# A change to a kernel

A Trainium2 kernel in Tile. Each change is traced through the code before it is run; then its result is given, and at the end why.

## The inputs

From the reference program:

~~~python
D_MODEL = 1024
BATCH = 1
SEQ = 512
DEPTH = 2
POOL_WINDOWS = (2, 4, 8, 16)
POOL_GROUPS = len(POOL_WINDOWS)
POOL_GROUP_DIM = D_MODEL // 8
POOL_DIM = POOL_GROUPS * POOL_GROUP_DIM
POOL_WMAX = max(POOL_WINDOWS)
HEAD_DIM = 64
N_Q_HEADS = D_MODEL // 128
N_KV_HEADS = 2
GQA_GROUP = N_Q_HEADS // N_KV_HEADS
ATTN_DIM = N_Q_HEADS * HEAD_DIM
KV_DIM = N_KV_HEADS * HEAD_DIM
WINDOW = 128
BLOCK = 128
ROPE_THETA = 500000.0
ROT_DIM = HEAD_DIM // 4
N_BRANCHES = 2
IN_DIM = POOL_DIM + ATTN_DIM + 2 * KV_DIM + N_BRANCHES * D_MODEL
D_FF = 2816
EPS = 1e-6
kernel_name = "hybrid_pool_swa_macaron"
_drawn_inputs = setup_inputs
def setup_inputs(seed: int = 0) -> dict:
    key = jax.random.key(seed)
    ks = jax.random.split(key, 17)
    f32 = jnp.float32
    def w(k, shape, fan_in):
        return jax.random.normal(k, shape, f32) * (fan_in ** -0.5)
    def gain(k, shape):
        return 1.0 + 0.05 * jax.random.normal(k, shape, f32)
    L = DEPTH
    return {
        "x": jax.random.normal(ks[0], (BATCH, SEQ, D_MODEL), f32),
        "ln_ffn1": gain(ks[1], (L, D_MODEL)),
        "w_ffn1_gu": w(ks[2], (L, D_MODEL, 2 * D_FF), D_MODEL),
        "w_ffn1_down": w(ks[3], (L, D_FF, D_MODEL), D_FF),
        "ln_mix": gain(ks[4], (L, D_MODEL)),
        "w_in": w(ks[5], (L, D_MODEL, IN_DIM), D_MODEL),
        "pool_w": w(ks[6], (L, POOL_GROUPS, POOL_GROUP_DIM, POOL_GROUP_DIM), POOL_GROUP_DIM),
        "pool_scale": 1.0 + 0.1 * jax.random.normal(ks[7], (L, POOL_DIM), f32),
        "w_pool_branch": w(ks[8], (L, POOL_DIM, D_MODEL), POOL_DIM),
        "q_norm": gain(ks[9], (L, HEAD_DIM)),
        "k_norm": gain(ks[10], (L, HEAD_DIM)),
        "sinks": 0.5 * jax.random.normal(ks[11], (L, N_Q_HEADS), f32),
        "w_attn_branch": w(ks[12], (L, ATTN_DIM, D_MODEL), ATTN_DIM),
        "w_out": w(ks[13], (L, D_MODEL, D_MODEL), D_MODEL),
        "ln_ffn2": gain(ks[14], (L, D_MODEL)),
        "w_ffn2_gu": w(ks[15], (L, D_MODEL, 2 * D_FF), D_MODEL),
        "w_ffn2_down": w(ks[16], (L, D_FF, D_MODEL), D_FF),
    }
def setup_inputs(seed=0):
    import zlib
    import numpy as np
    out = dict(_drawn_inputs(seed))
    spreads = {}
    factors = {'q_norm': 8.0, 'k_norm': 8.0, 'sinks': 49.945}
    for name, (base, spread) in spreads.items():
        noise = np.random.default_rng([zlib.crc32(name.encode()), seed]).standard_normal(out[name].shape)
        drawn = base * np.exp(spread * noise) if base else spread * noise
        out[name] = __import__('jax').numpy.asarray(drawn.astype(out[name].dtype))
    for name, factor in factors.items():
        out[name] = (out[name] * factor).astype(out[name].dtype)
    return out
~~~

## The kernel

This version passes the check below. Lines that stand in the diff are not repeated here, as marked.

~~~python
import numpy as np
import concourse.bass as bass
import concourse.tile as tile
from concourse import mybir
from concourse._compat import with_exitstack
F32 = mybir.dt.float32
F32R = mybir.dt.float32r
I32 = mybir.dt.int32
AF = mybir.ActivationFunctionType
ALU = mybir.AluOpType
AX = mybir.AxisListType
PSUM = bass.MemoryType.PSUM
P = 128
L = 2
S = 512
D = 1024
KT = D // P
FF = 2816
HALF = 11
NH = 2
NB = S // P
HQ = 8
HKV = 2
G = 4
HD = 64
# ... lines 26 to 38 stand in the diff
C_UT = C_LT + P
C_COS = C_UT + P
C_SIN = C_COS + NB * ROT
C_WC = C_SIN + NB * ROT
C_N = C_WC + 4 * 16
def _consts():
    c = np.zeros((P, C_N), np.float32)
    i = np.arange(P)
    c[:, C_ID:C_ID + P] = np.eye(P)
    c[:, C_LQ:C_LQ + P] = i[None, :] <= i[:, None]
    c[:, C_LT:C_LT + P] = i[:, None] <= i[None, :]
    c[:, C_UT:C_UT + P] = i[:, None] > i[None, :]
    inv = np.float32(500000.0) ** (-np.arange(0, ROT, 2, dtype=np.float32) / np.float32(ROT))
    ang = np.arange(S, dtype=np.float32)[:, None] * inv[None, :].astype(np.float32)
    cos, sin = np.cos(ang).astype(np.float32), np.sin(ang).astype(np.float32)
    cc = np.concatenate([cos, cos], 1).reshape(NB, P, ROT).transpose(1, 0, 2)
    ss = np.concatenate([-sin, sin], 1).reshape(NB, P, ROT).transpose(1, 0, 2)
    c[:, C_COS:C_COS + NB * ROT] = cc.reshape(P, -1)
    c[:, C_SIN:C_SIN + NB * ROT] = ss.reshape(P, -1)
    for g, w in enumerate(WIN):
        t = np.arange(16)
        c[:, C_WC + g * 16:C_WC + (g + 1) * 16] = (w / np.minimum(t + 1, w))[None, :]
    return c
class InOrder:
    def __init__(self, tc, engine):
        self.tc, self.engine = tc, engine
    def __getattr__(self, name):
        call = getattr(self.engine, name)
        return lambda *args, **kw: self.tc.keep_in_program_order(call(*args, **kw))
class Engines:
    def __init__(self, tc):
        nc = tc.nc
        self.tensor, self.vector, self.scalar, self.gpsimd, self.sync = (
            InOrder(tc, e) for e in (nc.tensor, nc.vector, nc.scalar, nc.gpsimd, nc.sync)
        )
@with_exitstack
# ... lines 75 to 81 stand in the diff
    vec = cp.tile([P, L, 3 * KT + 4], F32, name="vec")
    row = cp.tile([P, L, 2 * HD + HQ], F32, name="row")
    ones = cp.tile([P, P], F32, name="ones")
    x = xp.tile([P, KT, S], F32, name="x")
    nc.scalar.dma_start(out=vec, in_=vecs)
    nc.gpsimd.dma_start(out=row, in_=rows.rearrange("l n -> (l n)").partition_broadcast(P))
    nc.gpsimd.memset(ones, 1.0)
    nc.scalar.activation(out=sp.tile([P, 1], F32, name="warm"), in_=ones[:, 0:1], func=AF.Silu)
    ident = cst[:, C_ID:C_ID + P]
    def bc(ap, n, where=1):
        return ap.unsqueeze(where).broadcast_to([*ap.shape[:where], n, *ap.shape[where:]])
    def temp(name, dt=F32):
        return tp.tile([P, S], dt, name=name, tag="t")
    def split(hi, lo, src, scale=None):
        if scale is None:
            nc.scalar.copy(out=hi, in_=src)
            nc.vector.tensor_tensor(out=lo, in0=src, in1=hi.bitcast(F32), op=ALU.subtract)
        else:
            nc.scalar.activation(out=hi, in_=src, func=AF.Copy, scale=scale)
            nc.vector.scalar_tensor_tensor(
                out=lo, in0=src, scalar=scale, in1=hi.bitcast(F32), op0=ALU.mult, op1=ALU.subtract
            )
    class Weights:
        def __init__(self):
            self.plan, self.raw, self.done, self.at = [], [], [], 0
# ... lines 107 to 121 stand in the diff
                self.raw.append(wp.tile([P, CH], F32, name="raw"))
                nc.sync.dma_start(out=self.raw[-1][:, :n], in_=src)
        def new(self):
            self.done.append((wp.tile([P, CH], F32R, name="wh"), wp.tile([P, CH], F32R, name="wl")))
            return self.done[-1]
        def prep(self):
            c = len(self.done)
            if c < len(self.plan):
                wh, wl = self.new()
                n = self.plan[c][2]
                split(wh[:, :n], wl[:, :n], self.raw[c][:, :n])
                self.raw[c] = None
                self.load()
        def take(self, kind):
            c = self.at
            self.at += 1
            assert self.plan[c][0] == kind
            return self.done[c]
    W = Weights()
    def term(pt, i, n, wh, wl, ah, al):
# ... lines 142 to 156 stand in the diff
        t = sp.tile(list(v.shape), F32, name="rs_t%d" % v.shape[1])
        nc.vector.tensor_scalar(
            out=y.bitcast(I32), in0=v.bitcast(I32), scalar1=1, scalar2=None, op0=ALU.logical_shift_right
        )
        nc.vector.tensor_scalar(
            out=y.bitcast(I32), in0=y.bitcast(I32), scalar1=-1.0, scalar2=float(0x5F3759DF),
            op0=ALU.mult, op1=ALU.add,
        )
        for _ in range(3):
            nc.vector.tensor_tensor(out=t, in0=y, in1=y, op=ALU.mult)
            nc.vector.scalar_tensor_tensor(out=t, in0=t, scalar=-0.5, in1=v, op0=ALU.mult, op1=ALU.mult)
            nc.vector.scalar_tensor_tensor(out=y, in0=t, scalar=1.5, in1=y, op0=ALU.add, op1=ALU.mult)
    class Norm:
        def __init__(self, gain):
            self.gain = gain
            self.acc = None
        def split(self, k):
            if k == 0:
                self.h = xp.tile([P, KT, S], F32R, name="xgh")
                self.l = xp.tile([P, KT, S], F32R, name="xgl")
            split(self.h[:, k, :], self.l[:, k, :], x[:, k, :], scale=self.gain[:, k:k + 1])
        def square(self, k):
            if self.acc is None:
                self.acc = xp.tile([P, S], F32, name="ssq")
                nc.scalar.activation(out=self.acc, in_=x[:, k, :], func=AF.Square)
            else:
                sq = temp("sq")
                nc.scalar.activation(out=sq, in_=x[:, k, :], func=AF.Square)
                nc.vector.tensor_tensor(out=self.acc, in0=self.acc, in1=sq, op=ALU.add)
        def sums(self):
            pt = pa.tile([P, S], F32, name="pt_tp")
            for b in range(NB):
                nc.tensor.matmul(
                    pt[:, b:b + 1], self.acc[:, b * P:(b + 1) * P], ones[:, 0:1], start=True, stop=True
                )
            v = sp.tile([P, NB], F32, name="rs_v")
            nc.vector.tensor_scalar(
                out=v, in0=pt[:, :NB], scalar1=1.0 / D, scalar2=EPS, op0=ALU.mult, op1=ALU.add
            )
            self.rstd = xp.tile([P, NB], F32, name="rstd")
            rsqrt(self.rstd, v)
            self.diag = tp.tile([P, NB, P], F32, name="diag", tag="t")
            nc.vector.tensor_tensor(
                out=self.diag, in0=bc(ident, NB), in1=bc(self.rstd, P, 2), op=ALU.mult
            )
        def spread(self):
            pr = pa.tile([P, S], F32, name="pt_pv")
# ... lines 204 to 215 stand in the diff
        hid = {}
        def hidden(i, pg, pu):
            g, u = temp("g"), temp("u")
            nc.vector.tensor_tensor(out=g, in0=pg, in1=nm.R, op=ALU.mult)
            nc.scalar.activation(out=g, in_=g, func=AF.Silu)
            nc.vector.tensor_tensor(out=u, in0=pu, in1=nm.R, op=ALU.mult)
            nc.vector.tensor_tensor(out=u, in0=u, in1=g, op=ALU.mult)
            hid[i] = hp.tile([P, S], F32R, name=f"hh{i}"), hp.tile([P, S], F32R, name=f"hl{i}")
# ... lines 224 to 252 stand in the diff
                if h == NH - 1:
                    if nxt is not None:
                        nxt.split(m)
                        nxt.square(m)
                    if last:
                        nc.sync.dma_start(out=out[m * P:(m + 1) * P, :], in_=x[:, m, :])
                W.prep()
    @with_exitstack
    def mix(ctx, l, nm, nxt):
        mp = ctx.enter_context(tc.tile_pool(name="mp", bufs=1))
        rp = ctx.enter_context(tc.tile_pool(name="rp", bufs=RING))
        gains = row[:, l, 0:HD], row[:, l, HD:2 * HD]
        sinks = row[:, l, 2 * HD:]
        qs = [rp.tile([P, HQ, HD], F32, name="q", tag="r") for _ in range(NB)]
        wph, wpl = (rp.tile([P, 4 * P], F32R, name=n, tag="r") for n in ("wph", "wpl"))
        us = [rp.tile([P, S], F32, name="u", tag="r") for _ in WIN]
        kv = mp.tile([P, NB, 4, HD], F32, name="kv")
        qT = mp.tile([P, G, S], F32, name="qT")
        kT = mp.tile([P, S], F32, name="kT")
# ... lines 272 to 280 stand in the diff
                nx = temp("win")
                nc.vector.tensor_copy(out=nx[:, :step], in_=cur[:, :step])
                nc.vector.tensor_tensor(out=nx[:, step:], in0=cur[:, step:], in1=cur[:, :S - step], op=ALU.add)
                cur, step = nx, step * 2
            nc.vector.tensor_tensor(
                out=cur[:, 0:16], in0=cur[:, 0:16], in1=cst[:, C_WC + g * 16:C_WC + (g + 1) * 16], op=ALU.mult
            )
            d = temp("d")
            nc.vector.scalar_tensor_tensor(
                out=d, in0=cur, scalar=1.0 / w, in1=us[g], op0=ALU.mult, op1=ALU.subtract
            )
            dh, dl = temp("dh", F32R), temp("dl", F32R)
            split(dh, dl, d)
# ... lines 294 to 299 stand in the diff
            shape = [*z.shape[:-1], ROT]
            ra = sp.tile(shape, F32, name="ra", tag="ra")
            rb = sp.tile(shape, F32, name="rb", tag="rb")
            nc.vector.tensor_tensor(out=ra, in0=z[..., 0:ROT], in1=cos, op=ALU.mult)
# ... lines 304 to 310 stand in the diff
                nc.scalar.activation(out=sq, in_=qs[b], func=AF.Square)
                nc.vector.tensor_reduce(out=ss[:, b, 0:HQ], in_=sq, axis=AX.X, op=ALU.add)
            sq = tp.tile([P, NB, HKV, HD], F32, name="hsq", tag="t")
            nc.scalar.activation(out=sq, in_=kv[:, :, 0:HKV, :], func=AF.Square)
# ... lines 315 to 345 stand in the diff
            lo = max(b * P - P, 0)
            sc = pa.tile([P, G, 2 * P], F32, name="sc")
            for j in range(G):
                nc.tensor.matmul(
# ... lines 350 to 391 stand in the diff
            if b:
                nc.tensor.matmul(
                    pv[pr, :], kv[:, b - 1, 2 + h, :], p0.rearrange("p j t -> p (j t)"), start=True, stop=False
                )
# ... lines 396 to 425 stand in the diff
                    in_=pts[b // 2][:, (b % 2) * 256:(b % 2 + 1) * 256], func=AF.Copy, scale=nm.rstd[:, b:b + 1],
# ... lines 427 to 513 stand in the diff
        nxt = Norm(gain(l, 1))
        ffn(nm, nxt, False)
        nm, nxt = nxt, Norm(gain(l, 2))
        mix(l, nm, nxt)
        nm, nxt = nxt, (Norm(gain(l + 1, 0)) if l + 1 < L else None)
        ffn(nm, nxt, l + 1 == L)
        nm = nxt
def _tiles(w):
    k, f = w.shape
    return w.reshape(k // P, P, f // P, P).transpose(2, 1, 0, 3)
def _pack(i):
    f32 = lambda a: np.asarray(a, dtype=np.float32)
    i = {k: f32(v) for k, v in i.items()}
    g = {}
    g["xT"] = np.ascontiguousarray(i["x"][0].T)
    g["consts"] = _consts()
    col = lambda v: v.reshape(-1, P).T
    g["vecs"] = np.ascontiguousarray(np.stack([
        np.concatenate([col(i["ln_ffn1"][l]), col(i["ln_mix"][l]), col(i["ln_ffn2"][l]), col(i["pool_scale"][l])], 1)
        for l in range(L)], 1))
    g["rows"] = np.stack([
        np.concatenate([i["q_norm"][l], i["k_norm"][l], i["sinks"][l]])
        for l in range(L)])
    gu, dn = [], []
    for l in range(L):
# ... lines 539 to 548 stand in the diff
        w = i["w_in"][l]
# ... lines 550 to 566 stand in the diff
    return {k: np.ascontiguousarray(v) for k, v in g.items()}
_ORDER = ["xT", "consts", "vecs", "rows", "w_gu", "w_dn", "w_qkv", "w_u", "w_pool", "w_gate", "w_br", "w_out"]
def kernel(**inputs):
    import concourse.bacc as bacc
    from concourse.bass_utils import run_bass_kernel_spmd
    arrays = _pack(inputs)
    nc = bacc.Bacc("TRN2", target_bir_lowering=False, num_devices=1)
    args = [
        nc.dram_tensor(f"in_{n}", arrays[n].shape, mybir.dt.from_np(arrays[n].dtype), kind="ExternalInput").ap()
        for n in _ORDER
    ]
    out = nc.dram_tensor("out_xT", (D, S), F32, kind="ExternalOutput").ap()
    with tile.TileContext(nc) as tc:
        trunk(tc, *args, out)
    r = run_bass_kernel_spmd(nc, [{f"in_{n}": arrays[n] for n in _ORDER}], core_ids=[0])
    return np.ascontiguousarray(r.results[0]["out_xT"].T)[None]
~~~

## The check

Each version is built for the chip and then run in the instruction-level simulator with its race detector on. The run must end, and the outputs must be finite and agree with the reference within bounds. A version can fail by a data race, a semaphore race, a deadlock, NaN or inf, wrong values, a read of memory that it has not written, or a refusal by the build. The simulator fills memory that was never written with NaN and refuses most reads of bytes that still belong to an earlier tile. Tile gives a tile its slot at its first write; tiles of one tag take their slots in the order in which the code first writes them, while other ready work may be reordered; a deadlock over slots is found when the kernel is built.

## Change 1, to the kernel above

~~~diff
--- before.py
+++ after.py
@@ -26,13 +26,16 @@
 ROT = 16
 EPS = 1e-6
 WIN = (2, 4, 8, 16)
-CH = 2048
+CH = 1024
+DN = (6, 5)
 NEG = -1e30
 TB = 6
 RING = 20
-HEADS = (0, 1, 2, 3)
-ATT = ((1, 2, 3, 4), (2, 3, 4, 5), (4, 5, 6, 7), (5, 6, 7, 8), (7, 8, 9, 10), (8, 9, 10, 11), (10, 11, 12, 13), (11, 12, 13, 14))
-POOL = ((0, 1), (3, 4), (6, 7), (9, 10))
+SPREAD = 2
+NORMS = (0,)
+HEADS = ((1, 4, 5), (2, 6, 7), (5, 8, 9), (7, 11, 12))
+ATT = tuple(tuple(6 + 3 * n + d for d in (0, 1, 2, 4, 5, 6, 7)) for n in range(8))
+POOL = ((-3, -2, -1), (-2, -1, 0), (8, 9, 10), (14, 15, 16))
 C_ID = 0
 C_LQ = C_ID + P
 C_LT = C_LQ + P
@@ -75,7 +78,7 @@
 def trunk(ctx, tc, xT, consts, vecs, rows, w_gu, w_dn, w_qkv, w_u, w_pool, w_gate, w_br, w_out, out):
     nc = Engines(tc)
     pool = lambda name, bufs, **kw: ctx.enter_context(tc.tile_pool(name=name, bufs=bufs, **kw))
-    cp, wp, xp = pool("cp", 1), pool("wp", 2), pool("xp", 1)
+    cp, wp, xp = pool("cp", 1), pool("wp", 3), pool("xp", 1)
     tp, sp = pool("tp", TB), pool("sp", 2)
     ps, pa = pool("ps", 4, space=PSUM), pool("pa", 1, space=PSUM)
     cst = cp.tile([P, C_N], F32, name="cst")
@@ -107,15 +110,20 @@
             for l in range(L):
                 for f in range(2):
                     if f == 1:
-                        self.plan += [("u", w_u[l, 0], CH)]
-                        self.plan += [("qkv", w_qkv[l, i], CH) for i in range(3)]
-                        self.plan += [("u", w_u[l, 1], CH)]
-                        self.plan += [("gate", w_gate[l, i], CH) for i in range(8)]
-                        self.plan += [("br", w_br[l, i], CH) for i in range(4)]
-                        self.plan += [("out", w_out[l, i], CH) for i in range(4)]
+                        self.plan += [("u", w_u[l, i], CH) for i in range(2)]
+                        self.plan += [("qkv", w_qkv[l, i], CH) for i in range(6)]
+                        self.plan += [("u", w_u[l, i], CH) for i in range(2, 4)]
+                        self.plan += [("gate", w_gate[l, i], CH) for i in range(2 * KT)]
+                        self.plan += [("br", w_br[l, i], CH) for i in range(KT)]
+                        self.plan += [("out", w_out[l, i], CH) for i in range(KT)]
                     for h in range(NH):
-                        self.plan += [("gu", w_gu[l, f, h * HALF + i], CH) for i in range(HALF)]
-                        self.plan += [("dn", w_dn[l, f, h, m], HALF * P) for m in range(KT)]
+                        for i in range(h * HALF, (h + 1) * HALF):
+                            self.plan += [("gu", w_gu[l, f, i, j], CH) for j in range(2)]
+                        for m in range(KT):
+                            a = 0
+                            for n in DN:
+                                self.plan.append(("dn", w_dn[l, f, h, m, :, a * P:(a + n) * P], n * P))
+                                a += n
         def load(self):
             if len(self.raw) < len(self.plan):
                 _, src, n = self.plan[len(self.raw)]
@@ -142,15 +150,14 @@
         nc.tensor.matmul(pt, wh, ah, start=i == 0, stop=False)
         nc.tensor.matmul(pt, wh, al, start=False, stop=False)
         nc.tensor.matmul(pt, wl, ah, start=False, stop=i == n - 1)
-    def gemm(pt, terms):
+    def gemm(pt, terms, hooks={}):
         for i, t in enumerate(terms):
-            term(pt, i, len(terms), *t)
-    def gemm2(p0, t0, p1, t1, hooks={}):
-        for i, (a, b) in enumerate(zip(t0, t1)):
             if i in hooks:
                 hooks[i]()
-            term(p0, i, len(t0), *a)
-            term(p1, i, len(t1), *b)
+            term(pt, i, len(terms), *t)
+    def pairs(w, acts, base=0):
+        cols = [slice((base + k) * P, (base + k + 1) * P) for k in range(len(acts))]
+        return [(w[0][:, c], w[1][:, c], *a) for c, a in zip(cols, acts)]
     def mm():
         return ps.tile([P, S], F32, name="mm")
     def rsqrt(y, v):
@@ -204,12 +211,8 @@
             nc.tensor.matmul(pr, ones, self.diag.rearrange("p b t -> p (b t)"), start=True, stop=True)
             self.R = xp.tile([P, S], F32, name="R")
             nc.scalar.copy(out=self.R, in_=pr)
-        def terms(self, wh, wl, base):
-            return [
-                (wh[:, base + k * P:base + (k + 1) * P], wl[:, base + k * P:base + (k + 1) * P],
-                 self.h[:, k, :], self.l[:, k, :])
-                for k in range(KT)
-            ]
+        def terms(self, w):
+            return pairs(w, [(self.h[:, k, :], self.l[:, k, :]) for k in range(KT)])
     @with_exitstack
     def ffn(ctx, nm, nxt, last):
         hp = ctx.enter_context(tc.tile_pool(name="hp", bufs=1))
@@ -224,29 +227,42 @@
             split(*hid[i], u)
         for h in range(NH):
             for i in range(HALF):
-                wh, wl = W.take("gu")
-                pg, pu = mm(), mm()
-                hooks = {}
-                if h == 0 and i == 0 and nm is not first:
-                    hooks = {6: nm.sums}
-                elif h == 0 and i == 1:
-                    hooks = {4: lambda: (nm.spread(), hidden(0, *late))}
-                gemm2(pg, nm.terms(wh, wl, 0), pu, nm.terms(wh, wl, D), hooks)
-                if h == 0 and i == 0:
-                    late = pg, pu
-                    if nm is first:
-                        for k in range(KT):
-                            nm.square(k)
-                        nm.sums()
+                pts = mm(), mm()
+                if nm is first and h == i == 0:
+                    both = [nm.terms(W.take("gu")) for _ in range(2)]
+                    for k in range(KT):
+                        for pt, t in zip(pts, both):
+                            term(pt, k, KT, *t[k])
+                    for k in range(KT):
+                        nm.square(k)
+                    nm.sums()
+                    W.prep()
+                    late = pts
+                elif h == i == 0:
+                    gemm(pts[0], nm.terms(W.take("gu")))
+                    nm.sums()
+                    W.prep()
+                    gemm(pts[1], nm.terms(W.take("gu")))
+                    late = pts
                 else:
-                    hidden(i, pg, pu)
+                    spread = {}
+                    if h == 0 and i == 1:
+                        spread = {SPREAD: lambda: (nm.spread(), hidden(0, *late))}
+                    gemm(pts[0], nm.terms(W.take("gu")), spread)
+                    W.prep()
+                    gemm(pts[1], nm.terms(W.take("gu")))
+                    hidden(i, *pts)
                 W.prep()
             for m in range(KT):
-                wh, wl = W.take("dn")
                 pd = mm()
-                gemm(pd, [
-                    (wh[:, i * P:(i + 1) * P], wl[:, i * P:(i + 1) * P], *hid[i]) for i in range(HALF)
-                ])
+                a = 0
+                for n in DN:
+                    w = W.take("dn")
+                    for k, t in enumerate(pairs(w, [hid[a + j] for j in range(n)])):
+                        term(pd, a + k, HALF, *t)
+                    a += n
+                    if a < HALF:
+                        W.prep()
                 nc.vector.scalar_tensor_tensor(
                     out=x[:, m, :], in0=pd, scalar=0.5, in1=x[:, m, :], op0=ALU.mult, op1=ALU.add
                 )
@@ -272,9 +288,8 @@
         ph, pl, ah, al = (mp.tile([P, 4, S], F32R, name=n) for n in ("ph", "pl", "ah", "al"))
         nsink = sp.tile([P, HQ], F32, name="nsink")
         nc.vector.tensor_scalar(out=nsink, in0=sinks, scalar1=-1.0, scalar2=None, op0=ALU.mult)
-        def pooled(i, pts):
-            for j in range(2):
-                nc.vector.tensor_tensor(out=us[2 * i + j], in0=pts[j], in1=nm.R, op=ALU.mult)
+        def pooled(i, pt):
+            nc.vector.tensor_tensor(out=us[i], in0=pt, in1=nm.R, op=ALU.mult)
         def window(g):
             w, cur, step = WIN[g], us[g], 1
             while step < w:
@@ -294,6 +309,7 @@
             yield
             pt = pa.tile([P, S], F32, name="pt_pv")
             gemm(pt, [(wph[:, g * P:(g + 1) * P], wpl[:, g * P:(g + 1) * P], dh, dl)])
+            yield
             split(ph[:, g, :], pl[:, g, :], pt, scale=vec[:, l, 3 * KT + g:3 * KT + g + 1])
             yield
         def rotate(z, n, cos, sin):
@@ -304,7 +320,8 @@
             nc.vector.tensor_tensor(out=rb[..., 0:8], in0=z[..., 8:16], in1=sin[..., 0:8], op=ALU.mult)
             nc.vector.tensor_tensor(out=rb[..., 8:16], in0=z[..., 0:8], in1=sin[..., 8:16], op=ALU.mult)
             nc.vector.tensor_tensor(out=z[..., 0:ROT], in0=ra, in1=rb, op=ALU.add)
-        def heads():
+        rs = mp.tile([P, NB, HQ + HKV], F32, name="hrs")
+        def norms():
             ss = sp.tile([P, NB, HQ + HKV], F32, name="hss")
             for b in range(NB):
                 sq = tp.tile([P, HQ, HD], F32, name="hsq", tag="t")
@@ -315,31 +332,32 @@
             nc.vector.tensor_reduce(out=ss[:, :, HQ:], in_=sq, axis=AX.X, op=ALU.add)
             flat = ss.rearrange("p b h -> p (b h)")
             nc.vector.tensor_scalar(out=flat, in0=flat, scalar1=1.0 / HD, scalar2=EPS, op0=ALU.mult, op1=ALU.add)
-            rs = sp.tile([P, NB, HQ + HKV], F32, name="hrs")
             rsqrt(rs.rearrange("p b h -> p (b h)"), flat)
-            for b in range(NB):
-                z, n = qs[b], HQ
-                nc.vector.tensor_tensor(out=z, in0=z, in1=bc(rs[:, b, 0:HQ], HD, 2), op=ALU.mult)
-                nc.vector.tensor_tensor(out=z, in0=z, in1=bc(gains[0], HQ), op=ALU.mult)
-                rotate(z, HQ, *(bc(cst[:, c + b * ROT:c + (b + 1) * ROT], HQ) for c in (C_COS, C_SIN)))
-                if b == 0:
-                    z = kv[:, :, 0:HKV, :]
-                    nc.vector.tensor_tensor(out=z, in0=z, in1=bc(rs[:, :, HQ:], HD, 3), op=ALU.mult)
-                    nc.vector.tensor_tensor(out=z, in0=z, in1=bc(bc(gains[1], HKV), NB), op=ALU.mult)
-                    rotate(z, HKV, *(
-                        bc(cst[:, c:c + NB * ROT].rearrange("p (b d) -> p b d", b=NB), HKV, 2) for c in (C_COS, C_SIN)
-                    ))
-                yield
-                sl = slice(b * P, (b + 1) * P)
-                pt = pa.tile([P, S], F32, name="pt_tp")
-                for j in range(G):
-                    nc.tensor.transpose(
-                        pt[:, j * P:(j + 1) * P], qs[b][:, 2 * j:2 * j + 2, :].rearrange("p h d -> p (h d)"), ident
-                    )
-                pk = pa.tile([P, S], F32, name="pt_pv")
-                nc.tensor.transpose(pk[:, :P], kv[:, b, 0:2, :].rearrange("p h d -> p (h d)"), ident)
-                nc.scalar.copy(out=kT[:, sl], in_=pk[:, :P])
-                nc.scalar.copy(out=qT[:, :, sl], in_=pt.rearrange("p (j t) -> p j t", j=G))
+            z = kv[:, :, 0:HKV, :]
+            nc.vector.tensor_tensor(out=z, in0=z, in1=bc(rs[:, :, HQ:], HD, 3), op=ALU.mult)
+            nc.vector.tensor_tensor(out=z, in0=z, in1=bc(bc(gains[1], HKV), NB), op=ALU.mult)
+            rotate(z, HKV, *(
+                bc(cst[:, c:c + NB * ROT].rearrange("p (b d) -> p b d", b=NB), HKV, 2) for c in (C_COS, C_SIN)
+            ))
+            nc.vector.tensor_scalar(out=rs, in0=rs, scalar1=HD ** -0.5, scalar2=None, op0=ALU.mult)
+            yield
+        def heads(b):
+            z = qs[b]
+            nc.vector.tensor_tensor(out=z, in0=z, in1=bc(gains[0], HQ), op=ALU.mult)
+            rotate(z, HQ, *(bc(cst[:, c + b * ROT:c + (b + 1) * ROT], HQ) for c in (C_COS, C_SIN)))
+            yield
+            sl = slice(b * P, (b + 1) * P)
+            pt = pa.tile([P, S], F32, name="pt_tp")
+            for j in range(G):
+                nc.tensor.transpose(
+                    pt[:, j * P:(j + 1) * P], z[:, 2 * j:2 * j + 2, :].rearrange("p h d -> p (h d)"), ident
+                )
+            pk = pa.tile([P, S], F32, name="pt_pv")
+            nc.tensor.transpose(pk[:, :P], kv[:, b, 0:2, :].rearrange("p h d -> p (h d)"), ident)
+            yield
+            nc.scalar.copy(out=kT[:, sl], in_=pk[:, :P])
+            nc.scalar.copy(out=qT[:, :, sl], in_=pt.rearrange("p (j t) -> p j t", j=G))
+            yield
         def attend(b, h):
             pr = slice(h * HD, (h + 1) * HD)
             hs = slice(h * G, (h + 1) * G)
@@ -350,42 +368,45 @@
                     sc[:, j, (0 if b else P):], qT[pr, j, b * P:(b + 1) * P], kT[pr, lo:(b + 1) * P],
                     start=True, stop=True,
                 )
-            s = tp.tile([P, G, P], F32, name="s", tag="t")
+            s = sp.tile([P, G, P], F32, name="s")
             if b:
                 nc.scalar.copy(out=s, in_=sc[:, :, 0:P])
             else:
                 nc.gpsimd.memset(s, NEG)
+            yield
             nc.vector.copy_predicated(
                 out=s, mask=bc(cst[:, C_LQ:C_LQ + P].bitcast(I32), G), data=sc[:, :, P:]
             )
             m = sp.tile([P, G], F32, name="m")
             nc.vector.tensor_reduce(out=m, in_=s, axis=AX.X, op=ALU.max)
             nm_ = sp.tile([P, G], F32, name="nm")
-            nc.vector.scalar_tensor_tensor(
-                out=nm_, in0=m, scalar=-0.125, in1=nsink[:, hs], op0=ALU.mult, op1=ALU.min
-            )
+            scale = rs[:, b, 0:HQ].rearrange("p (j h) -> p h j", h=HKV)[:, h, :]
+            nc.vector.scalar_tensor_tensor(out=nm_, in0=m, scalar=-1.0, in1=scale, op0=ALU.mult, op1=ALU.mult)
+            nc.vector.tensor_tensor(out=nm_, in0=nm_, in1=nsink[:, hs], op=ALU.min)
+            es = sp.tile([P, G], F32, name="es")
+            nc.vector.tensor_tensor(out=es, in0=nm_, in1=sinks[:, hs], op=ALU.add)
             den = sp.tile([P, G], F32, name="den")
             for j in range(G):
                 nc.scalar.activation(
-                    out=s[:, j, :], in_=s[:, j, :], func=AF.Exp, bias=nm_[:, j:j + 1], scale=0.125,
+                    out=s[:, j, :], in_=s[:, j, :], func=AF.Exp, bias=nm_[:, j:j + 1], scale=scale[:, j:j + 1],
                     accum_out=den[:, j:j + 1],
                 )
-            es = sp.tile([P, G], F32, name="es")
-            nc.vector.tensor_tensor(out=es, in0=nm_, in1=sinks[:, hs], op=ALU.add)
             nc.scalar.activation(out=es, in_=es, func=AF.Exp)
             yield
             nc.vector.tensor_tensor(out=den, in0=den, in1=es, op=ALU.add)
             nc.vector.reciprocal(out=den, in_=den)
-            nc.vector.tensor_tensor(out=s, in0=s, in1=bc(den, P, 2), op=ALU.mult)
+            for j in range(G):
+                nc.scalar.activation(out=s[:, j, :], in_=s[:, j, :], func=AF.Copy, scale=den[:, j:j + 1])
             yield
             pt = pa.tile([P, S], F32, name="pt_tp")
             for j in range(G):
                 nc.tensor.transpose(pt[:, j * P:(j + 1) * P], s[:, j, :], ident)
             pt = pt.rearrange("p (j t) -> p j t", j=G)
-            p1 = tp.tile([P, G, P], F32, name="p1", tag="t")
+            yield
+            p1 = mp.tile([P, G, P], F32, name="p1")
             nc.vector.tensor_tensor(out=p1, in0=pt, in1=bc(cst[:, C_LT:C_LT + P], G), op=ALU.mult)
             if b:
-                p0 = tp.tile([P, G, P], F32, name="p0", tag="t")
+                p0 = mp.tile([P, G, P], F32, name="p0")
                 nc.vector.tensor_tensor(out=p0, in0=pt, in1=bc(cst[:, C_UT:C_UT + P], G), op=ALU.mult)
             yield
             pv = pa.tile([P, S], F32, name="pt_pv")
@@ -396,30 +417,53 @@
             nc.tensor.matmul(
                 pv[pr, :], kv[:, b, 2 + h, :], p1.rearrange("p j t -> p (j t)"), start=b == 0, stop=True
             )
+            yield
             sl = slice(b * P, (b + 1) * P)
             split(ah[pr, :, sl], al[pr, :, sl], pv[pr, :].rearrange("p (j t) -> p j t", j=G))
+            yield
+        work = [norms(), *(heads(b) for b in range(NB)), *(window(g) for g in range(len(WIN))),
+                *(attend(n // HKV, n % HKV) for n in range(NB * HKV))]
+        beside = {}
+        for g, at in zip(work, [NORMS, *HEADS, *POOL, *ATT]):
+            for t in at:
+                beside.setdefault(t, []).append(g)
         def side(t):
-            for g, steps in list(beside.get(t, ())):
-                for _ in range(steps):
-                    next(g, None)
-        wh, wl = W.take("u")
-        p0, p1 = mm(), mm()
-        gemm2(p0, nm.terms(wh, wl, 0), p1, nm.terms(wh, wl, D), {6: nm.sums})
-        W.prep()
-        late = p0, p1
-        for base in (-1, 0, 4):
-            wh, wl = W.take("qkv")
+            for g in beside.pop(t, ()):
+                next(g)
+        def tile_of(kind, t, evac):
+            pt = mm()
+            gemm(pt, nm.terms(W.take(kind)), {KT // 2: lambda: side(2 * t)})
+            evac(pt)
+            W.prep()
+            side(2 * t + 1)
+        late = []
+        for i in range(2):
+            late.append(mm())
+            gemm(late[i], nm.terms(W.take("u")))
+            if i == 0:
+                nm.sums()
+            W.prep()
+        for base, n in ((-1, 2), (0, 2), (4, 2)):
             pts = mm(), mm()
-            for b in range(NB):
-                pt = pts[b // 2][:, (b % 2) * 256:(b % 2 + 1) * 256]
-                sl = slice(b * P, (b + 1) * P)
-                gemm(pt, [
-                    (nm.h[:, k, sl], nm.l[:, k, sl], wh[:, k * 256:(k + 1) * 256], wl[:, k * 256:(k + 1) * 256])
-                    for k in range(KT)
-                ])
-                if base < 0 and b == 1:
-                    nm.spread()
-                    pooled(0, late)
+            for c in range(n):
+                w = W.take("qkv")
+                for b in range(NB):
+                    pt = pts[b // 2][:, (b % 2) * 256:(b % 2 + 1) * 256]
+                    for k in range(4):
+                        kt, rows, cols = 4 * c + k, slice(b * P, (b + 1) * P), slice(k * 256, (k + 1) * 256)
+                        ah_, al_, wh, wl = nm.h[:, kt, rows], nm.l[:, kt, rows], w[0][:, cols], w[1][:, cols]
+                        nc.tensor.matmul(pt, ah_, wh, start=kt == 0 and b % 2 == 0, stop=False)
+                        nc.tensor.matmul(pt, ah_, wl, start=False, stop=False)
+                        nc.tensor.matmul(pt, al_, wh, start=False, stop=kt == KT - 1)
+                    if base < 0 and c == 0 and b == 1:
+                        nm.spread()
+                        for i in range(2):
+                            pooled(i, late[i])
+                if c == 0:
+                    W.prep()
+                if base < 0 and c == 0:
+                    praw = temp("praw")
+                    nc.sync.dma_start(out=praw, in_=w_pool[l])
             for b in range(NB):
                 nc.scalar.activation(
                     out=(kv[:, b] if base < 0 else qs[b][:, base:base + 4, :]).rearrange("p h d -> p (h d)"),
@@ -427,87 +471,60 @@
                 )
             W.prep()
             if base < 0:
-                praw = temp("praw")
-                nc.sync.dma_start(out=praw, in_=w_pool[l])
                 split(wph, wpl, praw)
-        wh, wl = W.take("u")
-        p0, p1 = mm(), mm()
-        gemm2(p0, nm.terms(wh, wl, 0), p1, nm.terms(wh, wl, D))
-        hd = heads()
-        next(hd)
-        pooled(1, (p0, p1))
-        W.prep()
-        at = [attend(n // HKV, n % HKV) for n in range(NB * HKV)]
-        wd = [window(g) for g in range(len(WIN))]
-        beside = {}
-        for g, plan in [(hd, HEADS), *zip(at, ATT), *zip(wd, POOL)]:
-            for t in plan:
-                beside.setdefault(t, []).append((g, 1))
+            side(base // 4 - 2)
         z = []
-        for i in range(8):
-            wh, wl = W.take("gate")
-            for j in range(2):
-                pt = mm()
-                gemm(pt, nm.terms(wh, wl, j * D))
-                z.append(rp.tile([P, S], F32, name="z", tag="r"))
-                nc.vector.tensor_tensor(out=z[-1], in0=pt, in1=nm.R, op=ALU.mult)
-                if j == 1:
-                    W.prep()
-                side(2 * i + j)
+        for i in range(2):
+            tile_of("u", i, lambda pt: pooled(2 + i, pt))
+        for i in range(2 * KT):
+            z.append(rp.tile([P, S], F32, name="z", tag="r"))
+            tile_of(
+                "gate", 2 + i, lambda pt: nc.vector.tensor_tensor(out=z[-1], in0=pt, in1=nm.R, op=ALU.mult)
+            )
+        assert not beside
         y = []
-        for i in range(4):
-            wh, wl = W.take("br")
-            for j in range(2):
-                m = 2 * i + j
-                pts = mm(), mm()
-                for which, (pt, th, tl) in enumerate(((pts[0], ph, pl), (pts[1], ah, al))):
-                    base = (j * 2 + which) * 4 * P
-                    gemm(pt, [
-                        (wh[:, base + k * P:base + (k + 1) * P], wl[:, base + k * P:base + (k + 1) * P],
-                         th[:, k, :], tl[:, k, :])
-                        for k in range(4)
-                    ])
-                for k in (2 * m, 2 * m + 1):
-                    nc.scalar.activation(out=z[k], in_=z[k], func=AF.Sigmoid)
-                t0, t1 = temp("g"), temp("u")
-                nc.vector.tensor_tensor(out=t0, in0=pts[0], in1=z[2 * m], op=ALU.mult)
-                nc.vector.tensor_tensor(out=t1, in0=pts[1], in1=z[2 * m + 1], op=ALU.mult)
-                nc.vector.tensor_tensor(out=t1, in0=t1, in1=t0, op=ALU.add)
-                y.append((rp.tile([P, S], F32R, name="yh", tag="r"), rp.tile([P, S], F32R, name="yl", tag="r")))
-                split(*y[-1], t1)
+        for m in range(KT):
+            w = W.take("br")
+            pts = mm(), mm()
+            for i, (th, tl) in enumerate(((ph, pl), (ah, al))):
+                gemm(pts[i], pairs(w, [(th[:, k, :], tl[:, k, :]) for k in range(4)], 4 * i))
+            for k in (2 * m, 2 * m + 1):
+                nc.scalar.activation(out=z[k], in_=z[k], func=AF.Sigmoid)
+            t0, t1 = temp("g"), temp("u")
+            nc.vector.tensor_tensor(out=t0, in0=pts[0], in1=z[2 * m], op=ALU.mult)
+            nc.vector.tensor_tensor(out=t1, in0=pts[1], in1=z[2 * m + 1], op=ALU.mult)
+            nc.vector.tensor_tensor(out=t1, in0=t1, in1=t0, op=ALU.add)
+            y.append((rp.tile([P, S], F32R, name="yh", tag="r"), rp.tile([P, S], F32R, name="yl", tag="r")))
+            split(*y[-1], t1)
             W.prep()
-        for i in range(4):
-            wh, wl = W.take("out")
-            pts = mm(), mm()
-            t = [[
-                (wh[:, j * D + k * P:j * D + (k + 1) * P], wl[:, j * D + k * P:j * D + (k + 1) * P], *y[k])
-                for k in range(KT)
-            ] for j in range(2)]
-            gemm2(pts[0], t[0], pts[1], t[1])
-            for j in range(2):
-                m = 2 * i + j
-                nc.vector.tensor_tensor(out=x[:, m, :], in0=pts[j], in1=x[:, m, :], op=ALU.add)
-                nxt.split(m)
-                nxt.square(m)
+        for m in range(KT):
+            pt = mm()
+            gemm(pt, pairs(W.take("out"), y))
+            nc.vector.tensor_tensor(out=x[:, m, :], in0=pt, in1=x[:, m, :], op=ALU.add)
+            nxt.split(m)
+            nxt.square(m)
             W.prep()
     gain = lambda l, i: vec[:, l, i * KT:(i + 1) * KT]
     nm = first = Norm(gain(0, 0))
-    raw = wp.tile([P, CH], F32, name="raw")
-    W.raw.append(raw)
-    cut = lambda t, p: t.rearrange("p (j k f) -> p j k f", j=2, k=KT)[:, :, 2 * p:2 * p + 2, :]
+    raw = [wp.tile([P, CH], F32, name="raw") for _ in range(2)]
+    W.raw += raw
+    cut = lambda t, p: t[:, 2 * p * P:2 * (p + 1) * P]
     for k in range(KT):
         nc.sync.dma_start(out=x[:, k, :], in_=xT[k * P:(k + 1) * P, :])
         if k % 2 == 0:
-            nc.sync.dma_start(out=cut(raw, k // 2), in_=cut(W.plan[0][1], k // 2))
+            for c in range(2):
+                nc.sync.dma_start(out=cut(raw[c], k // 2), in_=cut(W.plan[c][1], k // 2))
     W.load()
     nc.scalar.dma_start(out=cst, in_=consts)
-    wh, wl = W.new()
+    new = [W.new() for _ in range(2)]
     for k in range(KT):
         nm.split(k)
         if k % 2 == 0:
-            h_, l_, r_ = (cut(t, k // 2) for t in (wh, wl, raw))
-            nc.vector.tensor_copy(out=h_, in_=r_)
-            nc.vector.tensor_tensor(out=l_, in0=r_, in1=h_.bitcast(F32), op=ALU.subtract)
+            for c in range(2):
+                h_, l_, r_ = (cut(t, k // 2) for t in (*new[c], raw[c]))
+                nc.vector.tensor_copy(out=h_, in_=r_)
+                nc.vector.tensor_tensor(out=l_, in0=r_, in1=h_.bitcast(F32), op=ALU.subtract)
+    W.load()
     W.load()
     W.prep()
     for l in range(L):
@@ -539,10 +556,10 @@
         for f in ("ffn1", "ffn2"):
             w = _tiles(i[f"w_{f}_gu"][l])
             n = FF // P
-            gu.append(np.stack([w[:n], w[n:]], 2).reshape(n, P, CH))
+            gu.append(np.stack([w[:n], w[n:]], 1).reshape(n, 2, P, CH))
             d = _tiles(i[f"w_{f}_down"][l])
             dn.append(d.reshape(KT, P, NH, HALF * P).transpose(2, 0, 1, 3))
-    g["w_gu"] = np.stack(gu).reshape(L, 2, FF // P, P, CH)
+    g["w_gu"] = np.stack(gu).reshape(L, 2, FF // P, 2, P, CH)
     g["w_dn"] = np.stack(dn).reshape(L, 2, NH, KT, P, HALF * P)
     qkv, u, gate, br, wo = [], [], [], [], []
     for l in range(L):
@@ -550,17 +567,15 @@
         wu, wq, wkv, wg = w[:, :512], w[:, 512:1024], w[:, 1024:1280], w[:, 1280:]
         wq = wq.reshape(D, HKV, G, HD).transpose(0, 2, 1, 3).reshape(D, 512)
         qkv.append(np.stack([
-            a.reshape(KT, P, 256).transpose(1, 0, 2).reshape(P, CH) for a in (wkv, wq[:, :256], wq[:, 256:])]))
-        u.append(_tiles(wu).reshape(2, 2, P, D).transpose(0, 2, 1, 3).reshape(2, P, CH))
+            a.reshape(2, 4, P, 256).transpose(0, 2, 1, 3).reshape(2, P, CH) for a in (wkv, wq[:, :256], wq[:, 256:])]).reshape(6, P, CH))
+        u.append(_tiles(wu).reshape(4, P, CH))
         t = _tiles(wg).reshape(2, KT, P, D)
-        gate.append(t.transpose(1, 2, 0, 3).reshape(KT, P, CH))
+        gate.append(t.transpose(1, 0, 2, 3).reshape(2 * KT, P, CH))
         a = _tiles(i["w_pool_branch"][l]).reshape(KT, P, 512)
         b = i["w_attn_branch"][l].reshape(HKV, G, HD, D).transpose(1, 0, 2, 3).reshape(512, D)
         b = _tiles(b).reshape(KT, P, 512)
-        t = np.stack([a, b], 2).reshape(4, 2, P, 2 * 512)
-        br.append(t.transpose(0, 2, 1, 3).reshape(4, P, CH))
-        t = _tiles(i["w_out"][l]).reshape(4, 2, P, D)
-        wo.append(t.transpose(0, 2, 1, 3).reshape(4, P, CH))
+        br.append(np.concatenate([a, b], 2))
+        wo.append(_tiles(i["w_out"][l]).reshape(KT, P, CH))
     g["w_qkv"], g["w_u"], g["w_gate"] = np.stack(qkv), np.stack(u), np.stack(gate)
     g["w_pool"] = i["pool_w"].transpose(0, 2, 1, 3).reshape(L, P, 4 * P)
     g["w_br"], g["w_out"] = np.stack(br), np.stack(wo)
~~~

### Trace

1. Hunks in the diff's order.
 - Constants: `CH` 2048 to 1024, `DN = (6, 5)`, and new step tables `NORMS`, `HEADS`, `ATT`, `POOL`.
 - `wp` goes from 2 to 3 buffers (tags `raw`, `wh`, `wl`).
 - `Weights.plan` is cut into half chunks.
 - `gemm` takes hooks, `pairs` is new, `gemm2` goes.
 - `Norm.terms` and `ffn` are rewritten over half chunks (`mm` banks, `hid`).
 - `mix`: `pooled` takes one tile; `window` gains a yield between its gemm (`pt_pv`) and its split.
 - `heads` splits into `norms` (`rs` now in `mp`) and `heads(b)` (`pt_tp`, `pt_pv`).
 - `attend` has more yields; `s` moves to `sp`, `p1` and `p0` to `mp`; the q scale moves into the Exp.
 - Driver: `side`, `tile_of`, qkv in two chunks with one start per bank, `br` and `out` per tile.
 - Prologue: two first chunks. `_pack` layouts follow.

2. Space, in bytes per partition. Constants, `vec`, `row`, `ones`: 2816+224+1088+512 = 4640. `xp`: 16384+32768+2048+2048+16 = 53264. `wp`: 9 x 4096 = 36864. `tp`: 12288. `rp`: 20 x 2048 = 40960. `mp`: 4096+8192+2048+32768+160+4096 = 51360. `sp`: `s` 4096, `ra`/`rb` 2048, small tiles about 1.3 KB. The sum is about 206.8 KB against about 212,800 bytes usable. PSUM: `mm` 4 banks, `pt_tp` 1, `pt_pv` 1, `sc` 2, which makes 8. It fits.

3. Does the qkv start flag lose a half? `start=kt == 0 and b % 2 == 0` clears the bank once, at b = 0 and b = 2. The odd b writes the other 256 columns with clear bits. The Trainium skill's PSUM page says that a matmul without the flag overwrites where the bit is clear and adds where it is set. At c = 1 kt starts at 4 and nothing clears. By these bits, as the page gives them for the chip, both halves sum all eight kt.

4. Scale algebra. Column order of `wq` is (G, HKV, HD), so position 2j+h is head (h, j). `"p (j h) -> p h j"` picks 2j+h, while `sinks[:, hs]` picks h*4+j, the reference order. `rs` is multiplied by `HD ** -0.5` after k has used it. The bias is min(-max*scale, -sink), so every Exp argument is at most about 0, and the sink term too, even with the large sinks. `NEG` at b = 0 times a positive scale stays finite.

5. Weight chunks. The first trip takes chunks 0 and 1; the prologue's `prep` made chunk 2. The two `W.prep()` calls make 3 and 4, in slots whose chunks 0 and 1 already have their matmuls issued. `DN` gives 6+5 = 11 tiles with one prep between and one after. One prep per take holds in `tile_of`, qkv, `br` and `out`. Packing: `w_gu` as (n, 2, P, 1024) and qkv as six chunks of four k-tiles match the indices used.

6. Yield counts. `norms` 1, `heads` 3, `window` 3, `attend` 7 (after the first `s` fill, after the `es` Exp, after the `den` scaling, after the transposes, after `p1`/`p0`, after the `pv` matmuls, after the split). The tables have 1, 3, 3 and 7 entries. `side` runs for -3 to 35 and the last entry is 6+21+7 = 34, so `assert not beside` holds.

7. Data order. Windows 0 and 1 read `us[0]`, `us[1]`, written in the first qkv chunk, before `side(-3)`. Window 2 at 8 and window 3 at 14 follow the u evacuations of tiles 0 and 1. `heads` finish at 5, 7, 9, 12; attends of b = 0, 1, 2, 3 start at 6, 12, 18, 24. `norms` at 0 follows the last q evacuation. These close.

8. One-buffer PSUM tag `pt_tp`. Heads write/read at 4/5, 6/7, 8/9, 11/12; attend n at 10+3n / 11+3n. At t = 11 the list order is heads(3), attend(0), attend(1), since `work` puts heads first. So heads(3) writes a new `pt_tp` before attend(0) issues its `p1` read. Is that a cycle? TensorE waits for the VectorE `p1` multiply, whose inputs are the transposes of t = 10 and `cst`. No VectorE instruction between needs a TensorE instruction after the wait. It is a stall, not a cycle.

9. One-buffer tag `pt_pv`. Windows write/read: -2/-1, -1/0, 9/10, 15/16. Heads: 4/5, 6/7, 8/9, 11/12. Attend n: 12+3n / 13+3n. At -1 window 0 reads before window 1 writes; at 9 heads(2) reads before window 2 writes; at 12 heads(3) reads before attend(0) writes. At t = 15, window(3) writes (`gemm(pt, [(wph...`) and its read, `split(ph[:, g, :], ...)`, is at 16. Attend(1), with base 9 and 9+6 = 15, also runs its sixth segment at 15: `pv = pa.tile([P, S], F32, name="pt_pv")` and its matmuls.

10. Is t = 15 also only a stall? The list for 15 is window(3), attend(1), attend(3); attend(2) has base 12 and 12+3 is not in its table. Attend(3) starts at 6+9 = 15 and is b = 1, h = 1.
 - TensorE order: window(3) gemm into tile A; attend(1) `pv` matmul, first write of tile B; attend(3) `sc` matmuls.
 - ScalarE order: attend(3) `nc.scalar.copy(out=s, in_=sc[:, :, 0:P])`; then, at `side(16)`, the split of A through `nc.scalar.activation(... func=AF.Copy, scale=scale)`.
 - B has the only `pt_pv` slot to take, and needs A's release, which needs the split's reads.

11. Follow the waits. The `pv` matmul waits for the ScalarE split of A. That split stands behind the `s` copy on ScalarE. The `s` copy needs the `sc` matmuls of attend(3). Those stand behind the `pv` matmul on TensorE. The circle closes. Could an engine step around it? `InOrder.__getattr__` passes every call through `self.tc.keep_in_program_order`, and `nc` is `Engines(tc)`, so tensor and scalar calls are both held in code order. First writes of one tag also follow code order, so B cannot pass A and A cannot be skipped.

12. Does something before free A? Its readers are only the two instructions in `split` at 16, and the VectorE half needs `hi` from the ScalarE half. No other slot exists: `pool("pa", 1, space=PSUM)`. The `side(16)` call comes after four gate terms, which are also behind the blocked TensorE matmul. At t = 18 and later no window is left, so this is the one such place.

13. Other rings. `s` in `sp`: attend n last reads at 10+3n, attend n+2 writes at 12+3n. `p1`: written 11+3n, read 12+3n, rewritten 14+3n. `sc` of n is last read at 7+3n, before 9+3n. Tag `t` with six slots: `dh`, `dl` are read one step on, with no other long holder. These close.

14. Weighing: layouts, space and first writes hold, and the arithmetic by the bits as the page gives them for the chip. The deciding place is `POOL`'s `(14, 15, 16)` against attend(1)'s `pt_pv` at 15: a slot cycle between TensorE and ScalarE that depends on no timing. It is expected to be found when the kernel is built, ahead of any numeric result, as a deadlock.

Verdict before the run: it deadlocks (chance of passing: 6 in 100).

### Result

The version deadlocked.

~~~text
DeadlockException: Deadlock detected!
Tile pt_pv_3590 (needed by I-3591, InstMatmult from kernel.py::70) is waiting for a slot of tag 'pt_pv' (without tag= or offset=, a tile's tag is its name) of pool 'pa' (bufs=1); all of that tag's slots are held by pt_pv_3586.
Tile raw_3653 (needed by I-3654, InstDMACopy from kernel.py::70) is waiting for a slot of tag 'raw' (without tag= or offset=, a tile's tag is its name) of pool 'wp' (bufs=3); all of that tag's slots are held by raw_3444, raw_3503, raw_3584.
If the tiles on a line above must be live at the same time, raise bufs= for their tag or give some of them another tag.
  line 594, in kernel: with tile.TileContext(nc) as tc:
~~~

## Why change 1 failed

Another version passed the same check. Against the failing version:

~~~diff
--- before.py
+++ after.py
@@ -35,7 +35,7 @@
 NORMS = (0,)
 HEADS = ((1, 4, 5), (2, 6, 7), (5, 8, 9), (7, 11, 12))
 ATT = tuple(tuple(6 + 3 * n + d for d in (0, 1, 2, 4, 5, 6, 7)) for n in range(8))
-POOL = ((-3, -2, -1), (-2, -1, 0), (8, 9, 10), (14, 15, 16))
+POOL = ((-3, -2, -1), (-2, -1, 0), (8, 9, 10), (13, 14, 14))
 C_ID = 0
 C_LQ = C_ID + P
 C_LT = C_LQ + P
@@ -444,17 +444,14 @@
                 nm.sums()
             W.prep()
         for base, n in ((-1, 2), (0, 2), (4, 2)):
-            pts = mm(), mm()
+            sc = pa.tile([P, G, 2 * P], F32, name="sc")
+            pts = mm()[:, :256], mm()[:, :256], sc[:, 0, :], sc[:, 2, :]
             for c in range(n):
                 w = W.take("qkv")
                 for b in range(NB):
-                    pt = pts[b // 2][:, (b % 2) * 256:(b % 2 + 1) * 256]
                     for k in range(4):
                         kt, rows, cols = 4 * c + k, slice(b * P, (b + 1) * P), slice(k * 256, (k + 1) * 256)
-                        ah_, al_, wh, wl = nm.h[:, kt, rows], nm.l[:, kt, rows], w[0][:, cols], w[1][:, cols]
-                        nc.tensor.matmul(pt, ah_, wh, start=kt == 0 and b % 2 == 0, stop=False)
-                        nc.tensor.matmul(pt, ah_, wl, start=False, stop=False)
-                        nc.tensor.matmul(pt, al_, wh, start=False, stop=kt == KT - 1)
+                        term(pts[b], kt, KT, nm.h[:, kt, rows], nm.l[:, kt, rows], w[0][:, cols], w[1][:, cols])
                     if base < 0 and c == 0 and b == 1:
                         nm.spread()
                         for i in range(2):
@@ -467,7 +464,7 @@
             for b in range(NB):
                 nc.scalar.activation(
                     out=(kv[:, b] if base < 0 else qs[b][:, base:base + 4, :]).rearrange("p h d -> p (h d)"),
-                    in_=pts[b // 2][:, (b % 2) * 256:(b % 2 + 1) * 256], func=AF.Copy, scale=nm.rstd[:, b:b + 1],
+                    in_=pts[b], func=AF.Copy, scale=nm.rstd[:, b:b + 1],
                 )
             W.prep()
             if base < 0:
~~~

At `side(15)` two first writes to tag `pt_pv` meet in a pool of one buffer. `POOL`'s `(14, 15, 16)` puts window(3)'s `gemm` there and its `split` at 16. Attend(1), base 9, runs `pv = pa.tile([P, S], F32, name="pt_pv")` and its matmuls at 9 + 6 = 15.

The message fits. `raw_3584` comes from the `W.prep()` just before `side(15)`. Between `pt_pv_3586` and `pt_pv_3590` lie three ids, the three matmuls of one `term`. So 3586 is likely the window's tile and 3590 attend(1)'s.

The `pv` matmul needs the slot, hence the reads in the `split`. That ScalarE instruction stands behind attend(3)'s `nc.scalar.copy(out=s, in_=sc[:, :, 0:P])`, also issued at 15. The copy needs the `sc` matmuls, which stand behind the blocked `pv` matmul on TensorE. `keep_in_program_order` lets neither engine step around. `raw_3653` is likely a consequence: the split that would free `raw_3444` queues behind the same engines.

The deciding rule comes from the code, the message and the check's text: one slot, first writes in code order, and queues in program order.

`POOL`'s `(13, 14, 14)` cures it. Attend(0)'s `pt_pv` is read at 13; the window's gemm and split run back to back at 14, before attend(1) writes at 15. The repair's other lines move the qkv sums to separate PSUM banks and touch no `pt_pv` tile.

On a chip. The build stops while the instructions are being ordered, so no program exists and nothing reaches a chip.

The trace in hindsight. The forecast was right, and by the true cause: steps 9 to 11, which found both `pt_pv` writes at 15 and closed the TensorE–ScalarE circle.

Step 13 is false in a side remark: "with no other long holder". In tag `t`, `diag` is held from `sums` to `spread`, and `praw` from the first qkv chunk to `split(wph, wpl, praw)`. Both end before `side(-3)`, so nothing follows from it.

The result supports step 8's finding that `pt_tp` at 11 is only a stall, since no `pt_tp` wait is listed and ordering reached 15. It leaves the numeric closings of steps 3 and 4 not run in the failing version.

To carry over. When a change splits a write and its evacuation across scheduled steps, list the write and read steps of every user of each one-buffer tag. Where a second write precedes the first tile's read in code order, follow each program-ordered engine queue to see whether that read waits, through another engine, on the second write.
